# A change to a kernel

A Trainium2 kernel in Tile for eight cores. Each change is traced through the code before it is run; then its result is given, and at the end why.

## The inputs

From the reference program:

~~~python
D_MODEL = 1024
BATCH = 1
SEQ = 1024
DEPTH = 1
CTX_LEN = 256
GRID_W = 64
POOL_WIDTH = D_MODEL
POOL_GROUPS = 4
POOL_GROUP_DIM = POOL_WIDTH // POOL_GROUPS
POOL_WINDOWS = (2, 4, 8, 16)
N_HEADS = 16
QK_NOPE = 128
QK_ROPE = 64
V_DIM = 128
Q_LORA = 256
KV_LORA = 128
MLA_WIDTH = N_HEADS * V_DIM
ROPE_THETA = 10000.0
Q_BLOCK = 128
NORM_EPS = 1e-6
IN_SPLITS = (POOL_WIDTH, POOL_WIDTH, Q_LORA, KV_LORA + QK_ROPE, MLA_WIDTH, D_MODEL, D_MODEL)
IN_WIDTH = sum(IN_SPLITS)
kernel_name = "hybrid_pool_mla_prefix_dit_block"
_drawn_inputs = setup_float32
def setup_float32(seed: int = 0) -> dict:
    key = jax.random.key(0)
    ks = jax.random.split(key, 20)
    f32 = jnp.float32
    n = lambda k, shape, s: jax.random.normal(k, shape, f32) * s
    return {
        "x": n(ks[0], (BATCH, SEQ, D_MODEL), 1.0),
        "c": n(ks[1], (BATCH, D_MODEL), 1.0),
        "ctx": n(ks[2], (BATCH, CTX_LEN, D_MODEL), 1.0),
        "c_ctx": n(ks[3], (D_MODEL,), 1.0),
        "ada_w": n(ks[4], (DEPTH, D_MODEL, 3 * D_MODEL), D_MODEL ** -0.5),
        "ada_b": n(ks[5], (DEPTH, 3 * D_MODEL), 0.02),
        "norm_g": 1.0 + n(ks[6], (DEPTH, D_MODEL), 0.05),
        "w_in": n(ks[7], (DEPTH, D_MODEL, IN_WIDTH), D_MODEL ** -0.5),
        "b_gate": n(ks[8], (DEPTH, 2 * D_MODEL), 0.02),
        "w_pool": n(ks[9], (DEPTH, POOL_GROUPS, POOL_GROUP_DIM, POOL_GROUP_DIM), POOL_GROUP_DIM ** -0.5),
        "pool_scale": 1.0 + n(ks[10], (DEPTH, POOL_WIDTH), 0.1),
        "q_norm_g": 1.0 + n(ks[11], (DEPTH, Q_LORA), 0.05),
        "w_qb": n(ks[12], (DEPTH, Q_LORA, N_HEADS * (QK_NOPE + QK_ROPE)), Q_LORA ** -0.5),
        "kv_norm_g": 1.0 + n(ks[13], (DEPTH, KV_LORA), 0.05),
        "w_kvb": n(ks[14], (DEPTH, KV_LORA, N_HEADS * (QK_NOPE + V_DIM)), KV_LORA ** -0.5),
        "w_proj_pool": n(ks[15], (DEPTH, POOL_WIDTH, D_MODEL), POOL_WIDTH ** -0.5),
        "w_proj_mla": n(ks[16], (DEPTH, MLA_WIDTH, D_MODEL), MLA_WIDTH ** -0.5),
        "w_out": n(ks[17], (DEPTH, D_MODEL, D_MODEL), D_MODEL ** -0.5),
        "final_g": 1.0 + n(ks[18], (D_MODEL,), 0.05),
    }
def setup_float32(seed=0):
    import zlib
    import numpy as np
    out = dict(_drawn_inputs(seed))
    spreads = {}
    factors = {'ctx': 8.0,
     'ada_b': 4.093,
     'norm_g': 2.679,
     'b_gate': 8.0,
     'q_norm_g': 8.0,
     'kv_norm_g': 8.0}
    for name, (base, spread) in spreads.items():
        noise = np.random.default_rng([zlib.crc32(name.encode()), seed]).standard_normal(out[name].shape)
        drawn = base * np.exp(spread * noise) if base else spread * noise
        out[name] = __import__('jax').numpy.asarray(drawn.astype(out[name].dtype))
    for name, factor in factors.items():
        out[name] = (out[name] * factor).astype(out[name].dtype)
    return out
def setup_inputs():
    return {k: jnp.asarray(v).astype(jnp.bfloat16) for k, v in setup_float32(0).items()}
~~~

## The kernel

This version passes the check below.

~~~python
import contextlib
import numpy as np
from concourse import mybir
import concourse.bass as bass
from concourse.masks import make_identity
F32 = mybir.dt.float32
BF = mybir.dt.bfloat16
F16 = mybir.dt.float16
AF = mybir.ActivationFunctionType
ALU = mybir.AluOpType
AX = mybir.AxisListType
GROUPS = [list(range(8))]
SYNC = (mybir.DependencyClass.Sync, mybir.DependencyReason.DATA)
def input_shard_spec():
    cores = ("core_a", "core_b", "hbm")
    return {
        "ctx": (None, cores, None),
        "ada_w": (None, None, cores),
        "ada_b": (None, cores),
    }
def _tables():
    grid_w, half = 64, 32
    t_row = np.repeat(np.arange(16, dtype=np.float32), grid_w)
    t_col = np.tile(np.arange(grid_w, dtype=np.float32), 16)
    inv = (1.0 / (10000.0 ** (np.arange(0, half, 2, dtype=np.float32) / half))).astype(np.float32)
    ar, ac = t_row[:, None] * inv, t_col[:, None] * inv
    ang = np.concatenate([ar, ar, ac, ac], axis=-1)
    cos, sin = np.cos(ang), np.sin(ang)
    sgn = np.concatenate([-np.ones(16), np.ones(16), -np.ones(16), np.ones(16)]).astype(np.float32)
    tab = np.zeros((8, 128, 1040), np.float16)
    kt = np.concatenate([cos, sin * sgn], axis=1).astype(np.float32)
    tab[:, :, 0:128] = kt.reshape(8, 128, 128)
    for r in range(8):
        c = cos[r * 128:(r + 1) * 128].T
        s = sin[r * 128:(r + 1) * 128].T
        tab[r, :, 128:256] = np.concatenate([c, c], 0)
        tab[r, :, 256:384] = np.concatenate([s, s], 0)
    rot = np.zeros((128, 128), np.float16)
    for b in range(2):
        for seg in range(2):
            o = b * 64 + seg * 32
            for j in range(16):
                rot[o + 16 + j, o + j] = -1.0
                rot[o + j, o + 16 + j] = 1.0
    tab[:, :, 384:512] = rot
    t = np.arange(1024)
    for g, w in enumerate((2, 4, 8, 16)):
        n = np.clip(t + w // 2, 0, 1024) - np.clip(t - w // 2, 0, 1024)
        tab[:, :, 512 + g * 128:640 + g * 128] = (1.0 / n).reshape(8, 1, 128)
    tab[:, :, 1024:1040] = 1.0
    tab[0, :, 1024:1032] = 0.0
    tab[7, :, 1032:1040] = 0.0
    return tab
def kernel(tc, ins, outs):
    with contextlib.ExitStack() as es:
        E = mybir.EngineType
        es.enter_context(tc.manual_schedule(engines={E.PE, E.DVE, E.Activation, E.SP, E.Pool}))
        _body(tc, ins, outs, es)
def _body(tc, ins, outs, es):
    nc = tc.nc
    out = outs[0]
    d_tab = nc.inline_tensor(_tables(), name="t_tab")
    w_in = ins["w_in"][0].rearrange("(k p) c -> p k c", p=128)
    w_qb = ins["w_qb"][0].rearrange("(k p) c -> p k c", p=128)
    sb = es.enter_context(tc.sbuf_pool(name="sb", bufs=1))
    wp = es.enter_context(tc.sbuf_pool(name="wp", bufs=6))
    at = es.enter_context(tc.sbuf_pool(name="at", bufs=2))
    a1 = es.enter_context(tc.sbuf_pool(name="a1", bufs=1))
    psr = es.enter_context(tc.psum_pool(name="psr", bufs=1))
    es0 = contextlib.ExitStack()
    ps0 = es0.enter_context(tc.psum_pool(name="ps0", bufs=5))
    def s_tile(shape, dt, name):
        return ps0.tile(shape, dt, name=name, tag="s")
    vec = sb.tile([16, 128], BF, name="vec")
    vec1 = sb.tile([11, 128], BF, name="vec1")
    vec2 = sb.tile([11, 128], BF, name="vec2")
    def rows(ap):
        return ap.rearrange("(k p) -> k p", p=128)
    nc.sync.dma_start(out=vec[0:8, :], in_=rows(ins["c"][0]))
    nc.scalar.dma_start(out=vec[8:16, :], in_=rows(ins["c_ctx"]))
    ada = wp.tile([128, 8, 384], BF, name="ada", tag="wch")
    ada_src = ins["ada_w"][0].rearrange("(k p) c -> p k c", p=128)
    nc.sync.dma_start(out=ada[:, 0:4, :], in_=ada_src[:, 0:4, :])
    nc.scalar.dma_start(out=ada[:, 4:8, :], in_=ada_src[:, 4:8, :])
    xh = sb.tile([48, 1024], BF, name="xh")
    nc.scalar.dma_start(out=xh[0:32, :], in_=ins["ctx"][0])
    pid = nc.sync.partition_id()
    xo = sb.tile([128, 1024], BF, name="xo")
    nc.sync.dma_start(out=xo[:], in_=ins["x"][0, bass.ds(pid * 128, 128), :])
    xr = ins["x"][0].rearrange("(r p) d -> r p d", p=128)
    nc.sync.dma_start(out=xh[32:40, :], in_=xr[bass.ds((pid + 7) % 8, 1), 120:128, :].rearrange("r p d -> (r p) d"))
    nc.sync.dma_start(out=xh[40:48, :], in_=xr[bass.ds((pid + 1) % 8, 1), 0:8, :].rearrange("r p d -> (r p) d"))
    wqkv = wp.tile([128, 8, 448], BF, name="wqkv", tag="wch")
    nc.sync.dma_start(out=wqkv[:, 0:4, :], in_=w_in[:, 0:4, 2048:2496])
    idb = sb.tile([128, 128], BF, name="idb")
    make_identity(nc, idb[:])
    mhalf = sb.tile([128, 4], F32, name="mhalf")
    nc.gpsimd.memset(mhalf[:], -0.5)
    warm = sb.tile([128, 1], F32, name="warm")
    nc.scalar.activation(warm[:], mhalf[:, 0:1], AF.Tanh)
    nc.gpsimd.dma_start(out=vec1[0:8, :], in_=rows(ins["norm_g"][0]))
    nc.gpsimd.dma_start(out=vec1[8:11, :], in_=rows(ins["ada_b"][0]))
    idh = sb.tile([128, 128], F16, name="idh")
    nc.vector.tensor_copy(idh[:], idb[:])
    st = sb.tile([128, 8], F32, name="st")
    nc.vector.memset(st[:], 1.0)
    s3 = sb.tile([128, 4], F32, name="s3")
    nc.vector.memset(s3[:], 1.0)
    ones_b = sb.tile([128, 128], BF, name="ones_b")
    nc.vector.memset(ones_b[:], 1.0)
    ones_h = sb.tile([128, 128], F16, name="ones_h")
    nc.vector.memset(ones_h[:], 1.0)
    nc.gpsimd.dma_start(out=vec2[0:2, :], in_=rows(ins["q_norm_g"][0]))
    nc.gpsimd.dma_start(out=vec2[2:3, :], in_=rows(ins["kv_norm_g"][0]))
    nc.gpsimd.dma_start(out=vec2[3:11, :], in_=rows(ins["pool_scale"][0]))
    qrp = sb.tile([128, 16, 128], F16, name="qrp")
    cka = sb.tile([128, 10, 129], F16, name="cka")
    nc.gpsimd.memset(qrp[:], 0.0)
    nc.gpsimd.memset(cka[:, :, 128:129], 1.0)
    def dummies(n):
        pdm = psr.tile([128, 384], F32, name="pdm", tag="f")
        for _ in range(n):
            nc.tensor.matmul(pdm[:], lhsT=ones_b[:], rhs=ada[:, 0, :], start=True, stop=True, skip_group_check=True)
    pv = s_tile([128, 16], BF, "pv")
    nc.tensor.transpose(pv[:], vec[:], idb[0:16, 0:16])
    vc = sb.tile([128, 16], F32, name="vc")
    nc.vector.tensor_copy(vc[:], pv[:])
    th = sb.tile([128, 16], F32, name="th")
    nc.scalar.activation(th[:], vc[:], AF.Tanh, scale=0.5)
    nc.vector.tensor_scalar(th[:], th[:], 0.5, 0.5, ALU.mult, ALU.add)
    sc = sb.tile([128, 2, 8], F16, name="sc")
    nc.vector.tensor_tensor(sc[:].rearrange("p a k -> p (a k)"), th[:], vc[:], ALU.mult)
    pv1 = s_tile([128, 11], BF, "pv1")
    nc.tensor.transpose(pv1[:], vec1[:], idb[0:11, 0:11])
    vc1 = sb.tile([128, 11], F32, name="vc1")
    nc.vector.tensor_copy(vc1[:], pv1[:])
    pa = s_tile([128, 3, 2], F32, "pa")
    for hh in range(2):
        for i in range(3):
            for k in range(hh * 4, hh * 4 + 4):
                nc.tensor.matmul(pa[:, i, :], lhsT=ada[:, k, i * 128:(i + 1) * 128], rhs=sc[:, :, k],
                                 start=(k == 0 and i == 0), stop=(k == 7), skip_group_check=True)
    adm = sb.tile([128, 3, 2], F32, name="adm")
    adm_i = nc.vector.tensor_tensor(adm[:], pa[:], vc1[:, 8:11].unsqueeze(2).to_broadcast([128, 3, 2]), ALU.add)
    pv2 = s_tile([128, 11], BF, "pv2")
    nc.tensor.transpose(pv2[:], vec2[:], idb[0:11, 0:11])
    vc2 = sb.tile([128, 11], F32, name="vc2")
    ps_half = sb.tile([128, 8], F32, name="ps_half")
    dummies(5)
    junk = sb.tile([128, 1024], BF, name="junk")
    junk2 = sb.tile([48, 1024], BF, name="junk2")
    nc.scalar.activation(junk[:], xo[:], AF.Square, scale=1.0 / 32, accum_out=st[:, 0:1])
    adg = sb.tile([128, 8, 6], F32, name="adg")
    with tc.collective(replica_groups=GROUPS, shared_outs=[adg[:]], sems=1) as cc:
        inc = cc.remote_dma_broadcast_einops(adg[:], adm[:].rearrange("p a b -> p (a b)"),
                                             remote_sem=cc.sems[0], repeat="R p f -> S p R f")
        nc.vector.scalar_tensor_tensor(junk2[:], xh[:], 1.0 / 1024, xh[:], ALU.mult, ALU.mult, accum_out=st[0:48, 1:2])
        nc.vector.tensor_scalar(st[:, 0:1], st[:, 0:1], 1e-6, None, ALU.add)
        nc.gpsimd.tensor_tensor(st[:, 2:3], st[:, 0:1], mhalf[:, 0:1], ALU.pow)
        nc.vector.tensor_scalar(st[:, 1:2], st[:, 1:2], 1e-6, None, ALU.add)
        nc.gpsimd.tensor_tensor(st[:, 3:4], st[:, 1:2], mhalf[:, 0:1], ALU.pow)
        cc.wait_inc(cc.sems[0], inc, acquire=[adg[:]])
    av = adg[:].rearrange("p r (i w) -> p (r i) w", w=2)
    dgx = sb.tile([128, 128], F16, name="dgx")
    nc.vector.tensor_scalar(dgx[:], idh[:], st[:, 2:3], None, ALU.mult)
    dgh = sb.tile([48, 48], F16, name="dgh")
    nc.vector.tensor_scalar(dgh[:], idh[0:48, 0:48], st[0:48, 3:4], None, ALU.mult)
    nc.vector.tensor_copy(vc2[:], pv2[:])
    nc.vector.tensor_scalar(ps_half[:], vc2[:, 3:11], 0.5, None, ALU.mult)
    pxo = []
    for ks in ((0, 1, 2), (3, 4, 5, 6), (7,)):
        t = s_tile([128, len(ks), 128], F32, "pxo") if len(ks) > 1 else psr.tile([128, 1, 128], F32, name="pxo7", tag="sm")
        for n, k in enumerate(ks):
            nc.tensor.matmul(t[:, n, :], lhsT=xo[:, k * 128:(k + 1) * 128], rhs=dgx[:], start=True, stop=True)
            pxo.append(t[:, n, :])
    pxh = s_tile([128, 8, 48], F32, "pxh")
    for k in range(8):
        nc.tensor.matmul(pxh[:, k, :], lhsT=xh[:, k * 128:(k + 1) * 128], rhs=dgh[:], start=True, stop=True)
    def held(dma, src):
        tc.add_manual_dep(dma.ins, src.ins.name, mybir.DependencyInfo(*SYNC), reason="exchange goes first")
    held(nc.sync.dma_start(out=wqkv[:, 4:8, :], in_=w_in[:, 4:8, 2048:2496]), adm_i)
    tab = sb.tile([128, 1040], F16, name="tab")
    nc.sync.dma_start(out=tab[:], in_=d_tab[bass.ds(pid, 1)].rearrange("r p t -> (r p) t"))
    wqbt, wkvt = [], []
    for g in range(4):
        t = sb.tile([128, 2, 768], BF, name=f"wqb{g}")
        wqbt.append(t)
        t = sb.tile([128, 1024], BF, name=f"wkv{g}")
        wkvt.append(t)
    def load_g(g):
        d1 = nc.sync.dma_start(out=wqbt[g][:], in_=w_qb[:, :, g * 768:(g + 1) * 768])
        d2 = nc.sync.dma_start(out=wkvt[g][:], in_=ins["w_kvb"][0][:, g * 1024:(g + 1) * 1024])
        return [d1, d2]
    load_g(0)
    load_g(1)
    W = {}
    def load_w(nm, col, k0, dst=None, after=None, ah=0):
        t = dst if dst is not None else wp.tile([128, 8, 512], BF, name="wch", tag="wch")
        src = ins[nm][0].rearrange("(k p) c -> p k c", p=128)[:, k0:k0 + 8, col:col + 512]
        for hh in range(2):
            d = nc.sync.dma_start(out=t[:, hh * 4:(hh + 1) * 4, :], in_=src[:, hh * 4:(hh + 1) * 4, :])
            if after is not None and hh == ah:
                held(d, after)
        W[(nm, col, k0)] = t
    qan = sb.tile([128, 256], F16, name="qan")
    qaT = sb.tile([128, 2, 128], F16, name="qaT")
    qnT = sb.tile([128, 16, 128], F16, name="qnT", tag="A")
    qtT = sb.tile([128, 16, 128], F16, name="qtT")
    wkT = sb.tile([128, 16, 128], BF, name="wkT", tag="G")
    wqr = sb.tile([128, 2, 16, 64], BF, name="wqr", tag="B")
    qraw = sb.tile([128, 8, 128], F16, name="qraw", tag="D")
    rtmp = sb.tile([128, 8, 128], F16, name="rtmp", tag="E")
    ctmp = sb.tile([128, 8, 128], F16, name="ctmp", tag="F")
    bg = sb.tile([16, 128], BF, name="bg")
    bgT = sb.tile([128, 16], F32, name="bgT")
    fg = sb.tile([1, 1024], BF, name="fg")
    rot_t = tab[:, 384:512]
    def q0(g):
        hs = slice(g * 4, g * 4 + 4)
        for k in range(2):
            nc.gpsimd.tensor_copy(wqr[:, k, hs], wqbt[g][:, k, :].rearrange("p (h c) -> p h c", c=192)[:, :, 128:192])
    def qA(g, alloc, copy):
        pw = alloc([128, 4, 128], BF, "pw")
        for j in range(4):
            nc.tensor.transpose(pw[:, j, :], wkvt[g][:, j * 256:j * 256 + 128], idb[:])
        copy(wkT[:, g * 4:g * 4 + 4, :], pw[:])
    def qB(g, alloc, copy):
        pn = alloc([128, 4, 128], F32, "pn")
        for j in range(4):
            for k in range(2):
                nc.tensor.matmul(pn[:, j, :], lhsT=wqbt[g][:, k, j * 192:j * 192 + 128], rhs=qaT[:, k, :],
                                 start=(k == 0), stop=(k == 1))
        copy(qnT[:, g * 4:g * 4 + 4, :], pn[:])
    def qC(g, alloc):
        pr = alloc([128, 2, 128], F32, "pr")
        for j in range(2):
            for k in range(2):
                nc.tensor.matmul(pr[:, j, :], lhsT=wqr[:, k, g * 4 + 2 * j:g * 4 + 2 * j + 2, :].rearrange("p a c -> p (a c)"),
                                 rhs=qaT[:, k, :], start=(k == 0), stop=(k == 1))
        nc.scalar.copy(qraw[:, g * 2:g * 2 + 2, :], pr[:])
    def qD(g, alloc):
        pt = alloc([128, 4, 128], F32, "pt")
        for j in range(4):
            h = g * 4 + j
            nc.tensor.matmul(pt[:, j, :], lhsT=wkT[:, h, :], rhs=qnT[:, h, :], start=True, stop=True)
        nc.scalar.copy(qtT[:, g * 4:g * 4 + 4, :], pt[:])
    def qE_mm(g, alloc):
        gs = slice(g * 2, g * 2 + 2)
        prr = alloc([128, 2, 128], F32, "prr")
        nc.tensor.matmul(prr[:], lhsT=rot_t, rhs=qraw[:, gs, :], start=True, stop=True)
        return prr
    def qE_ev(g, prr, eng):
        gs = slice(g * 2, g * 2 + 2)
        cosb = tab[:, 128:256].unsqueeze(1).to_broadcast([128, 2, 128])
        sinb = tab[:, 256:384].unsqueeze(1).to_broadcast([128, 2, 128])
        eng.tensor_tensor(ctmp[:, gs, :], qraw[:, gs, :], cosb, ALU.mult)
        nc.vector.tensor_tensor(rtmp[:, gs, :], prr[:], sinb, ALU.mult)
        qv = qrp[:].rearrange("p (a two) t -> p a two t", two=2)
        eng.tensor_tensor(qv[0:64, gs, 0, :], ctmp[0:64, gs, :], rtmp[0:64, gs, :], ALU.add)
        eng.tensor_tensor(qv[64:128, gs, 1, :], ctmp[64:128, gs, :], rtmp[64:128, gs, :], ALU.add)
    def qE(g, alloc, eng):
        qE_ev(g, qE_mm(g, alloc), eng)
    kall = sb.tile([128, 8, 320], F16, name="kall")
    with tc.collective(replica_groups=GROUPS, shared_outs=[kall[:]], sems=1) as cc:
        AB = sb.tile([128, 2, 8, 2], F32, name="AB")
        nc.vector.scalar_tensor_tensor(AB[:, 0], av[:, 8:16, :], 1.0,
                                       vc1[:, 0:8].unsqueeze(2).to_broadcast([128, 8, 2]), ALU.add, ALU.mult)
        nc.vector.tensor_copy(AB[:, 1], av[:, 0:8, :])
        hx = sb.tile([128, 8, 176], F16, name="hx")
        for k in range(3):
            nc.vector.tensor_scalar(hx[:, k, 8:136], pxo[k], AB[:, 0, k, 0:1], AB[:, 1, k, 0:1], ALU.mult, ALU.add)
        for k in range(3, 8):
            nc.scalar.activation(hx[:, k, 8:136], pxo[k], AF.Identity, bias=AB[:, 1, k, 0:1], scale=AB[:, 0, k, 0:1])
        tmpc = sb.tile([128, 8, 48], F32, name="tmpc")
        nc.vector.tensor_tensor(tmpc[:, :, 0:32], pxh[:, :, 0:32], AB[:, 0, :, 1:2].to_broadcast([128, 8, 32]), ALU.mult)
        nc.vector.tensor_tensor(hx[:, :, 144:176], tmpc[:, :, 0:32], AB[:, 1, :, 1:2].to_broadcast([128, 8, 32]), ALU.add)
        pq = s_tile([128, 192], F32, "pq")
        for n, k in enumerate((0, 3, 1, 4, 2, 5, 6, 7)):
            nc.tensor.matmul(pq[:], lhsT=hx[:, k, 8:136], rhs=wqkv[:, k, 256:448], start=(n == 0), stop=(n == 7))
        pc = s_tile([32, 192], F32, "pc")
        for k in range(8):
            nc.tensor.matmul(pc[:], lhsT=hx[:, k, 144:176], rhs=wqkv[:, k, 256:448], start=(k == 0), stop=(k == 7))
        pqq = s_tile([128, 256], F32, "pqq")
        for k in range(8):
            nc.tensor.matmul(pqq[:], lhsT=hx[:, k, 8:136], rhs=wqkv[:, k, 0:256], start=(k == 0), stop=(k == 7))
        pay = sb.tile([128, 256], F16, name="pay")
        payc = sb.tile([32, 256], F16, name="payc")
        krr = sb.tile([128, 64], F32, name="krr")
        r3 = sb.tile([128, 3], F32, name="r3")
        nc.scalar.activation(junk[:, 0:128], pq[:, 0:128], AF.Square, scale=128 ** -0.5, accum_out=s3[:, 0:1])
        nc.vector.tensor_copy(krr[:], pq[:, 128:192])
        t1 = sb.tile([128, 64], F32, name="t1")
        t2 = sb.tile([128, 64], F32, name="t2")
        kv4 = krr[:].rearrange("p (s h j) -> p s h j", s=2, h=2)
        sn4 = tab[:, 64:128].rearrange("p (s h j) -> p s h j", s=2, h=2)
        t24 = t2[:].rearrange("p (s h j) -> p s h j", s=2, h=2)
        nc.vector.tensor_tensor(t1[:], krr[:], tab[:, 0:64], ALU.mult)
        nc.vector.tensor_scalar(s3[:, 0:1], s3[:, 0:1], 1e-6, None, ALU.add)
        nc.gpsimd.tensor_tensor(r3[:, 0:1], s3[:, 0:1], mhalf[:, 0:1], ALU.pow)
        nc.vector.tensor_tensor(t24[:, :, 0, :], kv4[:, :, 1, :], sn4[:, :, 0, :], ALU.mult)
        nc.vector.tensor_tensor(t24[:, :, 1, :], kv4[:, :, 0, :], sn4[:, :, 1, :], ALU.mult)
        nc.vector.tensor_tensor(pay[:, 128:192], t1[:], t2[:], ALU.add)
        nc.vector.tensor_copy(pay[:, 0:128], pq[:, 0:128])
        nc.scalar.activation(junk[0:32, 0:128], pc[:, 0:128], AF.Square, scale=128 ** -0.5, accum_out=s3[0:32, 1:2])
        nc.vector.tensor_scalar(s3[:, 1:2], s3[:, 1:2], 1e-6, None, ALU.add)
        nc.gpsimd.tensor_tensor(r3[:, 1:2], s3[:, 1:2], mhalf[:, 0:1], ALU.pow)
        nc.vector.tensor_copy(pay[:, 192:256], pay[:, 128:192])
        nc.scalar.copy(payc[:, 0:192], pc[:])
        nc.scalar.copy(payc[:, 192:256], payc[:, 128:192])
        nc.scalar.activation(junk[:, 0:256], pqq[:], AF.Square, scale=1.0 / 16, accum_out=s3[:, 2:3])
        dgk = sb.tile([128, 128], F16, name="dgk")
        nc.vector.tensor_scalar(dgk[:], idh[:], r3[:, 0:1], None, ALU.mult)
        nc.vector.tensor_scalar(s3[:, 2:3], s3[:, 2:3], 1e-6, None, ALU.add)
        nc.gpsimd.tensor_tensor(r3[:, 2:3], s3[:, 2:3], mhalf[:, 0:1], ALU.pow)
        dgc = sb.tile([32, 32], F16, name="dgc")
        nc.vector.tensor_scalar(dgc[:], idh[0:32, 0:32], r3[0:32, 1:2], None, ALU.mult)
        ppr = s_tile([128, 160], F32, "ppr")
        ppt = s_tile([128, 160], F32, "ppt")
        nc.tensor.matmul(ppr[:, 0:128], lhsT=pay[:, 128:256], rhs=idh[:], start=True, stop=True)
        nc.tensor.matmul(ppr[:, 128:160], lhsT=payc[:, 128:256], rhs=idh[0:32, 0:32], start=True, stop=True)
        nc.tensor.matmul(ppt[:, 0:128], lhsT=pay[:, 0:128], rhs=dgk[:], start=True, stop=True)
        nc.tensor.matmul(ppt[:, 128:160], lhsT=payc[:, 0:128], rhs=dgc[:], start=True, stop=True)
        mine = sb.tile([128, 2, 160], F16, name="mine")
        nc.scalar.copy(mine[:, 1, :], ppr[:])
        mine_i = nc.vector.tensor_scalar(mine[:, 0, :], ppt[:], vc2[:, 2:3], None, ALU.mult)
        inc = cc.remote_dma_broadcast_einops(kall[:], mine[:].rearrange("p a t -> p (a t)"),
                                             remote_sem=cc.sems[0], repeat="R p f -> S p R f")
        nc.scalar.copy(qan[:], pqq[:])
        for g in range(2):
            q0(g)
        nc.gpsimd.dma_start(out=bg[:], in_=ins["b_gate"].rearrange("a (k p) -> (a k) p", p=128))
        nc.gpsimd.dma_start(out=fg[:], in_=ins["final_g"].rearrange("(a d) -> a d", a=1))
        dgq = sb.tile([128, 128], F16, name="dgq")
        nc.vector.tensor_scalar(dgq[:], idh[:], r3[:, 2:3], None, ALU.mult)
        qA(0, s_tile, nc.vector.tensor_copy)
        pqa = s_tile([128, 2, 128], F32, "pqa")
        for j in range(2):
            nc.tensor.matmul(pqa[:, j, :], lhsT=qan[:, j * 128:(j + 1) * 128], rhs=dgq[:], start=True, stop=True)
        for j in range(2):
            nc.vector.tensor_scalar(qaT[:, j, :], pqa[:, j, :], vc2[:, j:j + 1], None, ALU.mult)
        qA(1, s_tile, nc.vector.tensor_copy)
        qB(0, s_tile, nc.scalar.copy)
        qC(0, s_tile)
        qB(1, s_tile, nc.vector.tensor_copy)
        qC(1, s_tile)
        qD(0, s_tile)
        qE(0, s_tile, nc.vector)
        qD(1, s_tile)
        qE(1, s_tile, nc.gpsimd)
        cc.wait_inc(cc.sems[0], inc, acquire=[kall[:]])
    mb = tab[:, 1024:1040].unsqueeze(1).to_broadcast([128, 8, 16])
    nc.vector.tensor_tensor(tmpc[:, :, 32:48], pxh[:, :, 32:48], AB[:, 0, :, 0:1].to_broadcast([128, 8, 16]), ALU.mult)
    nc.gpsimd.tensor_tensor(tmpc[:, :, 32:48], tmpc[:, :, 32:48], AB[:, 1, :, 0:1].to_broadcast([128, 8, 16]), ALU.add)
    nc.gpsimd.tensor_tensor(hx[:, :, 0:8], tmpc[:, :, 32:40], mb[:, :, 0:8], ALU.mult)
    nc.gpsimd.tensor_tensor(hx[:, :, 136:144], tmpc[:, :, 40:48], mb[:, :, 8:16], ALU.mult)
    load_w("w_in", 2496, 0, after=mine_i, ah=1)
    load_g(2)
    load_w("w_in", 3008, 0)
    load_w("w_in", 0, 0)
    load_g(3)
    load_w("w_in", 512, 0)
    load_w("w_in", 3520, 0)
    load_w("w_in", 1024, 0)
    wpool = sb.tile([128, 4, 2, 256], BF, name="wpool")
    nc.sync.dma_start(out=wpool[:], in_=ins["w_pool"][0].rearrange("g (k p) d -> p g k d", p=128))
    load_w("w_in", 1536, 0)
    wo = [sb.tile([128, 8, 512], BF, name=f"wo{i}") for i in range(2)]
    for i in range(2):
        load_w("w_out", 512 * i, 0, dst=wo[i])
    load_w("w_in", 4032, 0)
    for i in range(4):
        load_w("w_in", 4544 + 512 * i, 0)
    for i in range(2):
        load_w("w_proj_pool", 512 * i, 0)
    for k0 in range(2):
        for i in range(2):
            load_w("w_proj_mla", 512 * i, 8 * k0)
    kcx = sb.tile([128, 2, 2, 128], F16, name="kcx")
    kal4 = kall[:].rearrange("p r (a t) -> p a r t", a=2)
    for a in range(2):
        nc.scalar.copy(kcx[:, a].rearrange("p b t -> p (b t)").rearrange("p (r t) -> p r t", t=32),
                       kal4[:, a, :, 128:160])
    def key(a, kt):
        return kall[:, kt, a * 160:a * 160 + 128] if kt < 8 else kcx[:, a, kt - 8, :]
    es0.close()
    psS = es.enter_context(tc.psum_pool(name="psS", bufs=1, reuse_waits="tile"))
    S = psS.tile([128, 2, 10, 128], F32, name="S")
    Sbank = S[:].rearrange("p a k q -> p (a k q)")
    zT = sb.tile([128, 16, 128], BF, name="zT")
    gm2 = sb.tile([128, 16, 128], BF, name="gm2")
    gp2 = sb.tile([128, 8, 128], BF, name="gp2")
    H = {}
    def scores(h):
        for kt in (range(10) if h % 2 == 0 else (2, 3, 4, 5, 6, 7, 8, 9, 0, 1)):
            shared = (kt >= 8) if h % 2 == 0 else (kt < 2)
            for a, q in enumerate((qtT, qrp)):
                m = nc.tensor.matmul(S[:, h % 2, kt, :], lhsT=key(a, kt), rhs=q[:, h, :], start=(a == 0), stop=(a == 1), skip_group_check=True)
                if h and not shared:
                    for d in (H[h - 1]["dmax"], H[h - 1]["dsub"]):
                        tc.declare_no_dep(m.ins, d.ins, reason="other banks")
    def d_max(h):
        mx = at.tile([128, 128], BF, name="mx", tag="mx")
        d = nc.vector.tensor_reduce(mx[:], S[:, h % 2].rearrange("p k q -> p q k"), axis=AX.X, op=ALU.max)
        H[h] = dict(mx=mx, dmax=d)
        return d
    def p_maxT(h):
        pm = psr.tile([128, 128], BF, name="pm", tag="sm")
        nc.tensor.transpose(pm[:], H[h]["mx"][:], idb[:])
        nm = at.tile([128, 1], F32, name="nm", tag="nm")
        nc.vector.reduce_max(nm[:], pm[:], axis=AX.X)
        D = at.tile([128, 128], BF, name="D", tag="D")
        nc.vector.tensor_scalar(D[:], idb[:], nm[:], None, ALU.mult)
        H[h]["D"] = D
    def p_bcast(h):
        pb = psr.tile([128, 128], F32, name="pb", tag="sm")
        nc.tensor.matmul(pb[:], lhsT=ones_b[:], rhs=H[h]["D"][:], start=True, stop=True)
        mbc = at.tile([128, 128], F32, name="mbc", tag="mbc")
        nc.scalar.copy(mbc[:], pb[:])
        H[h]["mbc"] = mbc
    def d_sub(h):
        sx = at.tile([128, 10, 128], F32, name="sx", tag="sx")
        H[h]["dsub"] = nc.vector.tensor_tensor(sx[:], S[:, h % 2], H[h]["mbc"][:].unsqueeze(1).to_broadcast([128, 10, 128]), ALU.subtract)
        H[h]["sx"] = sx
        return H[h]["dsub"]
    def a_exp(h):
        P = at.tile([128, 10, 128], BF, name="P", tag="P")
        nc.scalar.activation(P[:], H[h]["sx"][:], AF.Exp, scale=192 ** -0.5)
        H[h]["P"] = P
    def p_pv(h):
        po = psr.tile([128, 129], F32, name="po", tag="po")
        for kt in range(10):
            nc.tensor.matmul(po[:], lhsT=H[h]["P"][:, kt, :], rhs=cka[:, kt, :], start=(kt == 0), stop=(kt == 9))
        H[h]["po"] = po
    def d_rcp(h):
        ri = at.tile([128, 1], F32, name="ri", tag="ri")
        nc.vector.reciprocal(ri[:], H[h]["po"][:, 128:129])
        oc = at.tile([128, 128], F16, name="oc", tag="oc")
        nc.scalar.activation(oc[:], H[h]["po"][:, 0:128], AF.Copy, scale=ri[:])
        H[h]["oc"] = oc
    def p_oT(h):
        poT = psr.tile([128, 128], F16, name="poT", tag="sm")
        nc.tensor.transpose(poT[:], H[h]["oc"][:], idh[:])
        ocT = at.tile([128, 128], F16, name="ocT", tag="ocT")
        nc.scalar.copy(ocT[:], poT[:])
        H[h]["ocT"] = ocT
    def p_wv(h):
        pz = psr.tile([128, 128], F32, name="pz", tag="sm")
        g, j = h // 4, h % 4
        nc.tensor.matmul(pz[:], lhsT=wkvt[g][:, j * 256 + 128:j * 256 + 256], rhs=H[h]["ocT"][:], start=True, stop=True)
        H[h]["pz"] = pz
    def d_z(h):
        nc.vector.scalar_tensor_tensor(zT[:, h, :], H[h]["pz"][:], 0.5, gm2[:, h, :], ALU.mult, ALU.mult)
    def f_alloc(shape, dt, name):
        return psr.tile(shape, dt, name=name, tag="f")
    def f_gate(dst, base, g):
        w = W[("w_in", base, 0)]
        box = {}
        def mm(j, k):
            def go():
                if not box:
                    box["p"] = f_alloc([128, 4, 128], F32, "pg")
                nc.tensor.matmul(box["p"][:, j, :], lhsT=w[:, k, j * 128:(j + 1) * 128], rhs=hx[:, k, 8:136],
                                 start=(k == 0), stop=(k == 7))
            return go
        def evac():
            tg = at.tile([128, 4, 128], F16, name="tg", tag="tg")
            xg = at.tile([128, 4, 128], F16, name="xg", tag="xg")
            nc.scalar.activation(tg[:], box["p"][:], AF.Tanh, scale=0.5)
            nc.scalar.copy(xg[:], box["p"][:])
            nc.gpsimd.tensor_tensor(tg[:], tg[:], xg[:], ALU.mult)
            nc.gpsimd.tensor_tensor(dst[:, g * 4:(g + 1) * 4, :], tg[:], xg[:], ALU.add)
        return [mm(j, k) for j in range(4) for k in range(8)], evac
    uT = sb.tile([128, 8, 144], F32, name="uT")
    dT = sb.tile([128, 8, 128], F16, name="dT")
    zpT = sb.tile([128, 8, 128], BF, name="zpT")
    def pool_part(g):
        src = uT[:, 2 * g:2 * g + 2, :]
        width = 144
        for lv in range(g + 1):
            step = 1 << lv
            dst = a1.tile([128, 2, 144], F32, name=f"pl{lv % 2}", tag=f"pl{lv % 2}")
            width -= step
            nc.gpsimd.tensor_tensor(dst[:, :, 0:width], src[:, :, 0:width], src[:, :, step:step + width], ALU.add)
            src = dst
        o = 8 - (1 << g)
        m = a1.tile([128, 2, 128], F32, name="plm", tag="plm")
        cb = tab[:, 512 + g * 128:640 + g * 128].unsqueeze(1).to_broadcast([128, 2, 128])
        nc.gpsimd.tensor_tensor(m[:], src[:, :, o:o + 128], cb, ALU.mult)
        nc.gpsimd.tensor_tensor(dT[:, 2 * g:2 * g + 2, :], m[:], uT[:, 2 * g:2 * g + 2, 8:136], ALU.subtract)
    def f_u(tiles):
        box = {}
        def mm(n, ct, k):
            def go():
                if not box:
                    box["p"] = f_alloc([128, len(tiles), 144], F32, "pu")
                w = W[("w_in", 512 * (ct // 4), 0)]
                c0 = (ct % 4) * 128
                nc.tensor.matmul(box["p"][:, n, :], lhsT=w[:, k, c0:c0 + 128], rhs=hx[:, k, 0:144],
                                 start=(k == 0), stop=(k == 7))
            return go
        def evac():
            nc.scalar.copy(uT[:, tiles[0]:tiles[-1] + 1, :], box["p"][:])
            for g in range(4):
                if 2 * g + 1 in tiles:
                    pool_part(g)
        return [mm(n, ct, k) for n, ct in enumerate(tiles) for k in range(8)], evac
    def f_pool(hf):
        box = {}
        def mm(j, k):
            def go():
                if not box:
                    box["p"] = psr.tile([128, 4, 128], F32, name="pp", tag="po")
                g, e = (hf * 4 + j) // 2, j % 2
                nc.tensor.matmul(box["p"][:, j, :], lhsT=wpool[:, g, k, e * 128:(e + 1) * 128], rhs=dT[:, 2 * g + k, :],
                                 start=(k == 0), stop=(k == 1))
            return go
        def evac():
            for j in range(4):
                ct = hf * 4 + j
                nc.vector.scalar_tensor_tensor(zpT[:, ct, :], box["p"][:, j, :], ps_half[:, ct:ct + 1], gp2[:, ct, :], ALU.mult, ALU.mult)
        return [mm(j, k) for j in range(4) for k in range(2)], evac
    late = {}
    def lazy(name, shape, dt, tag):
        if name not in late:
            late[name] = sb.tile(shape, dt, name=name, tag=tag)
        return late[name]
    def f_m(i):
        w = W[("w_in", 4544 + 512 * i, 0)]
        box = {}
        def mm(j, k):
            def go():
                if not box:
                    box["p"] = f_alloc([128, 4, 128], F32, "pmg")
                nc.tensor.matmul(box["p"][:, j, :], lhsT=w[:, k, j * 128:(j + 1) * 128], rhs=hx[:, k, 8:136], start=(k == 0), stop=(k == 7))
            return go
        def evac():
            thm = lazy("thm", [128, 4, 512], F16, "A")
            for j in range(4):
                nc.scalar.activation(thm[:, i, j * 128:(j + 1) * 128], box["p"][:, j, :], AF.Tanh, scale=0.5, bias=bgT[:, i * 4 + j:i * 4 + j + 1])
        return [mm(j, k) for j in range(4) for k in range(8)], evac
    def f_pp(i):
        w = W[("w_proj_pool", 512 * i, 0)]
        box = {}
        def mm(j, k):
            def go():
                if not box:
                    box["p"] = f_alloc([128, 4, 128], F32, "py")
                nc.tensor.matmul(box["p"][:, j, :], lhsT=w[:, k, j * 128:(j + 1) * 128], rhs=zpT[:, k, :], start=(k == 0), stop=(k == 7))
            return go
        def evac():
            mgp = lazy("mgp", [128, 2, 512], BF, "B")
            nc.vector.scalar_tensor_tensor(mgp[:, i, :], late["thm"][:, i, :], 1.0, box["p"][:].rearrange("p a t -> p (a t)"), ALU.add, ALU.mult)
        return [mm(j, k) for j in range(4) for k in range(8)], evac
    gbc = sb.tile([128, 1024], F32, name="gbc")
    fgb = sb.tile([128, 1024], BF, name="fgb")
    Dgs = []
    for hf in range(2):
        Dg = a1.tile([128, 4, 128], F16, name=f"Dg{hf}")
        for j in range(4):
            nc.gpsimd.tensor_scalar(Dg[:, j, :], idh[:], av[:, 16 + hf * 4 + j, 0:1], 0.5, ALU.mult, ALU.mult)
        Dgs.append(Dg)
    def po_alloc(shape, dt, name):
        return psr.tile(shape, dt, name=name, tag="po")
    def f_rows(hf):
        box = {}
        Dg = Dgs[hf]
        def go():
            box["p"] = po_alloc([128, 512], F32, "pgb")
            nc.tensor.matmul(box["p"][:], lhsT=ones_h[:], rhs=Dg[:].rearrange("p a b -> p (a b)"), start=True, stop=True)
        def evac():
            nc.scalar.copy(gbc[:, hf * 512:(hf + 1) * 512], box["p"][:])
        return [go], evac
    def f_fg(hf):
        box = {}
        def go():
            box["p"] = po_alloc([128, 512], F32, "pfg")
            nc.tensor.matmul(box["p"][:], lhsT=ones_b[0:1, :], rhs=fg[:, hf * 512:(hf + 1) * 512], start=True, stop=True)
        def evac():
            nc.scalar.copy(fgb[:, hf * 512:(hf + 1) * 512], box["p"][:])
        return [go], evac
    def qp(fn, g, *a):
        return [lambda: fn(g, po_alloc, *a)], None
    def qe(g):
        box = {}
        def go():
            box["p"] = qE_mm(g, po_alloc)
        return [go], lambda: qE_ev(g, box["p"], nc.gpsimd)
    fillers = {
        0: [f_gate(gm2, 2496, 0)],
        1: [f_gate(gm2, 3008, 1), qp(qA, 2, nc.scalar.copy)],
        2: [f_u([0, 1, 2]), qp(qB, 2, nc.scalar.copy)],
        3: [f_u([3, 4, 5]), qp(qC, 2)],
        4: [f_u([6, 7]), qp(qD, 2)],
        5: [f_gate(gm2, 3520, 2), qe(2)],
        6: [f_gate(gp2, 1024, 0), qp(qA, 3, nc.scalar.copy)],
        7: [f_gate(gp2, 1536, 1), qp(qB, 3, nc.scalar.copy)],
        8: [f_gate(gm2, 4032, 3), qp(qC, 3)],
        9: [f_m(0), qp(qD, 3)],
        10: [f_m(1), qe(3)],
        11: [f_m(2), f_pool(0)],
        12: [f_m(3), f_pool(1)],
        13: [f_pp(0), f_fg(0)],
        14: [f_pp(1), f_fg(1)],
    }
    def fgroup(s, i):
        fs = fillers.get(s, [])
        return fs[i] if i < len(fs) else ([], None)
    pm_ins = []
    def pm_mm(hs):
        for h in hs:
            for j in range(8):
                w = W[("w_proj_mla", 512 * (j // 4), 8 * (h // 8))]
                m = nc.tensor.matmul(Sbank[:, j * 128:(j + 1) * 128], lhsT=w[:, h % 8, (j % 4) * 128:(j % 4 + 1) * 128],
                                     rhs=zT[:, h, :], start=(h == 0 and j % 4 == 0), stop=(h == 15), skip_group_check=True)
                pm_ins.append(m)
                for d in ("dmax", "dsub"):
                    if d in H.get(15, {}):
                        tc.declare_no_dep(m.ins, H[15][d].ins, reason="other banks")
    def keys_rows():
        for g in range(2):
            pk = psr.tile([128, 5, 128], F16, name="pk", tag=("po", "sm")[g])
            for j in range(5):
                nc.tensor.transpose(pk[:, j, :], key(0, g * 5 + j), idh[:])
            nc.scalar.copy(cka[:, g * 5:(g + 1) * 5, 0:128], pk[:])
    pend = []
    for s in range(0, 16):
        if s < 16:
            scores(s)
        for ev in pend:
            ev()
        pend = []
        if 2 <= s:
            p_oT(s - 2)
        if s == 0:
            keys_rows()
        mm0, ev0 = fgroup(s, 0)
        mm1, ev1 = fgroup(s, 1)
        na = 8 if s == 0 else (len(mm0) * 13) // 16
        nb = na + len(mm0) // 10
        for f in mm0[:na]:
            f()
        if s == 15:
            pm_mm(range(0, 4))
        if s < 16:
            d = d_max(s)
            if s == 15:
                for m in pm_ins:
                    tc.declare_no_dep(d.ins, m.ins, reason="other banks")
        if 1 <= s <= 16:
            a_exp(s - 1)
        if s < 16:
            p_maxT(s)
        if 1 <= s <= 16:
            p_pv(s - 1)
        for f in mm0[na:nb]:
            f()
        if s < 16:
            p_bcast(s)
        if s == 0:
            f, ev = f_rows(0)
            f[0]()
            ev()
        if s == 1:
            pbg = psr.tile([128, 16], BF, name="pbg", tag="sm")
            nc.tensor.transpose(pbg[:], bg[:], idb[0:16, 0:16])
            nc.vector.tensor_scalar(bgT[:], pbg[:], 0.5, None, ALU.mult)
        for f in mm0[nb:]:
            f()
        if s == 15:
            pm_mm(range(4, 7))
        if 1 <= s <= 16:
            d_rcp(s - 1)
        for f in mm1:
            f()
        if s == 0:
            f, ev = f_rows(1)
            f[0]()
            ev()
        if 2 <= s:
            p_wv(s - 2)
        if s == 5:
            q0(3)
        if s == 1:
            q0(2)
        if s < 16:
            d = d_sub(s)
            if s == 15:
                for m in pm_ins:
                    tc.declare_no_dep(d.ins, m.ins, reason="other banks")
        if 2 <= s:
            d_z(s - 2)
        if s in (9, 10, 11, 12):
            i, kk = (s - 9) // 2, ((s - 9) % 2) * 4
            nc.gpsimd.tensor_tensor(wo[i][:, kk:kk + 4, :], wo[i][:, kk:kk + 4, :],
                                    gbc[:, i * 512:(i + 1) * 512].unsqueeze(1).to_broadcast([128, 4, 512]), ALU.mult)
        pend = [ev for ev in (ev0, ev1) if ev is not None]
    a_exp(15)
    p_oT(14)
    pm_mm(range(7, 10))
    p_pv(15)
    p_wv(14)
    d_rcp(15)
    d_z(14)
    pm_mm(range(10, 13))
    p_oT(15)
    pm_mm((13,))
    p_wv(15)
    d_z(15)
    pm_mm((14,))
    mgT = sb.tile([128, 8, 128], BF, name="mgT", tag="E")
    thm, mgp = late["thm"], late["mgp"]
    pm_mm((15,))
    sf = sb.tile([128, 4], F32, name="sf")
    py2 = []
    for i in range(2):
        t = psr.tile([128, 512], F32, name="pw2", tag=("po", "f")[i])
        nc.tensor.matmul(t[:], lhsT=idb[:], rhs=xo[:, i * 512:(i + 1) * 512], start=True, stop=False)
        py2.append(t)
    pdm = psr.tile([128, 512], F32, name="pdm", tag="sm")
    for i in range(2):
        tm = a1.tile([128, 512], BF, name=f"tm{i}")
        nc.vector.scalar_tensor_tensor(tm[:], thm[:, 2 + i, :], 1.0, Sbank[:, i * 512:(i + 1) * 512], ALU.add, ALU.mult)
        nc.vector.tensor_tensor(mgT[:, i * 4:(i + 1) * 4, :].rearrange("p a t -> p (a t)"), tm[:], mgp[:, i, :], ALU.add)
    for n in range(4):
        nc.tensor.matmul(pdm[:], lhsT=idb[:], rhs=xo[:, 0:512], start=True, stop=True, skip_group_check=True)
    for k0 in (0, 4):
        for i in range(2):
            for k in range(k0, k0 + 4):
                nc.tensor.matmul(py2[i][:], lhsT=mgT[:, k, :], rhs=wo[i][:, k, :], start=False, stop=(k == 7))
    for i in range(2):
        nc.scalar.activation(junk[:, i * 512:(i + 1) * 512], py2[i][:], AF.Square, scale=1.0 / 32, accum_out=sf[:, i:i + 1])
    nc.vector.scalar_tensor_tensor(sf[:, 2:3], sf[:, 0:1], 1e-6, sf[:, 1:2], ALU.add, ALU.add)
    nc.gpsimd.tensor_tensor(sf[:, 3:4], sf[:, 2:3], mhalf[:, 0:1], ALU.pow)
    fin = sb.tile([128, 1024], BF, name="fin", tag="F")
    for i in range(2):
        sl = slice(i * 512, (i + 1) * 512)
        nc.vector.scalar_tensor_tensor(fin[:, sl], py2[i][:], sf[:, 3:4], fgb[:, sl], ALU.mult, ALU.mult)
    for i in range(2):
        fall = wp.tile([128, 8, 512], BF, name="fall", tag="wch")
        with tc.collective(replica_groups=GROUPS, shared_outs=[fall[:]], sems=1) as cc:
            inc = cc.remote_dma_broadcast_einops(fall[:], fin[:, i * 512:(i + 1) * 512], remote_sem=cc.sems[0], repeat="R p f -> S p R f")
            cc.wait_inc(cc.sems[0], inc, acquire=[fall[:]])
        nc.sync.dma_start(out=out[0].rearrange("(r p) d -> p r d", p=128)[:, :, i * 512:(i + 1) * 512], in_=fall[:])
~~~

## The check

Each version is built for the chip and then run in the instruction-level simulator with its race detector on. The run must end, and the outputs must be finite and agree with the reference within bounds. A version can fail by a data race, a semaphore race, a deadlock, NaN or inf, wrong values, a read of memory that it has not written, or a refusal by the build. The simulator fills memory that was never written with NaN and refuses most reads of bytes that still belong to an earlier tile. Tile gives a tile its slot at its first write; tiles of one tag take their slots in the order in which the code first writes them, while other ready work may be reordered; a deadlock over slots is found when the kernel is built.

## Change 1, to the kernel above

~~~diff
--- before.py
+++ after.py
@@ -2,7 +2,9 @@
 import numpy as np
 from concourse import mybir
 import concourse.bass as bass
+from concourse.libnrt import PhysicalAddress
 from concourse.masks import make_identity
+from concourse.replica_groups import get_dma_mask_from_physical, logical_to_physical_core_id
 F32 = mybir.dt.float32
 BF = mybir.dt.bfloat16
 F16 = mybir.dt.float16
@@ -732,12 +734,22 @@
     nc.vector.scalar_tensor_tensor(sf[:, 2:3], sf[:, 0:1], 1e-6, sf[:, 1:2], ALU.add, ALU.add)
     nc.gpsimd.tensor_tensor(sf[:, 3:4], sf[:, 2:3], mhalf[:, 0:1], ALU.pow)
     fin = sb.tile([128, 1024], BF, name="fin", tag="F")
+    fall = [wp.tile([128, 8, 512], BF, name="fall", tag="wch") for _ in range(2)]
+    with tc.collective(replica_groups=GROUPS, shared_outs=[f[:] for f in fall], sems=2) as cc:
+        for i in range(2):
+            sl = slice(i * 512, (i + 1) * 512)
+            nc.vector.scalar_tensor_tensor(fin[:, sl], py2[i][:], sf[:, 3:4], fgb[:, sl], ALU.mult, ALU.mult)
+        for arm in tc.SwitchCoreId([mybir.EngineType.Pool], n=128):
+            rank = arm.logical % 8
+            first = arm.logical - rank
+            phys = [logical_to_physical_core_id(first + r) for r in range(8)]
+            masks = [get_dma_mask_from_physical(p, phys[0]) if p != phys[0] else 0xFFFF for p in phys]
+            to = PhysicalAddress.from_phys(phys[0])
+            for i in range(2):
+                cc.remote_dma(fall[i][:, rank, :], fin[:, i * 512:(i + 1) * 512], remote_sem=cc.sems[i],
+                              pid=to.pnc, routing_id=to.rid, dma_engine_mask=masks[rank])
+            if rank == 0:
+                for i in range(2):
+                    cc.wait_inc(cc.sems[i], sum(bin(m).count("1") for m in masks), acquire=[fall[i][:]])
     for i in range(2):
-        sl = slice(i * 512, (i + 1) * 512)
-        nc.vector.scalar_tensor_tensor(fin[:, sl], py2[i][:], sf[:, 3:4], fgb[:, sl], ALU.mult, ALU.mult)
-    for i in range(2):
-        fall = wp.tile([128, 8, 512], BF, name="fall", tag="wch")
-        with tc.collective(replica_groups=GROUPS, shared_outs=[fall[:]], sems=1) as cc:
-            inc = cc.remote_dma_broadcast_einops(fall[:], fin[:, i * 512:(i + 1) * 512], remote_sem=cc.sems[0], repeat="R p f -> S p R f")
-            cc.wait_inc(cc.sems[0], inc, acquire=[fall[:]])
-        nc.sync.dma_start(out=out[0].rearrange("(r p) d -> p r d", p=128)[:, :, i * 512:(i + 1) * 512], in_=fall[:])
+        nc.sync.dma_start(out=out[0].rearrange("(r p) d -> p r d", p=128)[:, :, i * 512:(i + 1) * 512], in_=fall[i][:])
~~~

### Trace

1. The hunks, in order.
- Imports: `PhysicalAddress`, `get_dma_mask_from_physical` and `logical_to_physical_core_id`. No buffer is touched.
- `fall` becomes a list of two `[128, 8, 512]` BF tiles, tag `wch`, pool `wp` (bufs=6), both named before the exchange.
- One collective with `sems=2` and both tiles in `shared_outs` replaces two collectives with `sems=1`.
- The two `fin` writes on Vector move inside the collective.
- A `SwitchCoreId` over Pool with n=128 issues two `cc.remote_dma` per core, each to one address (`phys[0]`), with an engine mask.
- `cc.wait_inc` with `acquire` stands under `if rank == 0`.
- The two output DMAs on SP stay outside the switch and read `fall[i][:]`.

2. Slots. A `wch` tile of 8 x 512 BF takes 8 x 512 x 2 = 8192 bytes per partition. The passing code already created two `fall` tiles in this tag, so the sizes and the number of tiles are unchanged. Order of first use: `ada`, `wqkv`, then the weight chunks, the last four being `w_proj_mla`, then `fall[0]` and `fall[1]`.
Does naming both together make a slot cycle? With six slots, the two new tiles need the slots of the sixth-last and fifth-last earlier tiles, which are the two `w_proj_pool` chunks if allocation goes in turn. Those are read by `f_pp(0)` and `f_pp(1)` in rounds 13 and 14. Neither reader needs `fall`. All six prior chunks have their last read before `fin` exists. No cycle.

3. The `fin` writes. For i=0 the slice is 0:512, for i=1 it is 512:1024. Operands: `py2[i]` in PSUM as the one PSUM tensor, `sf[:, 3:4]` as an SBUF pointer scalar, `fgb[:, sl]` in SBUF. Output is SBUF. That is the same instruction as before. The Trainium skill's PSUM page allows one tensor input from PSUM on Vector, and there is one. `fin` reuses tag `F`, last held by `ctmp`, whose final read is in `qE_ev(3)`, long before. Closed.

4. Pool and its operands. `cc.remote_dma` reads `fin`, which is SBUF, and writes `fall`, also SBUF. No PSUM operand reaches Pool. The source is `[128, 512]` and the destination `fall[i][:, rank, :]` is `[128, 512]`, so the shapes agree. Pool's previous compute instruction is the `pow` into `sf[:, 3:4]`, which feeds the Vector writes of `fin`; Pool then needs `fin`. The chain Pool, Vector, Pool has no back edge.

5. The switch by hand.
- `arm.logical` = 0: rank 0, first 0, `to` = physical core of logical 0, mask `masks[0]` = 0xFFFF. It sends its own rows to `fall[i][:, 0, :]` on itself.
- `arm.logical` = 3: rank 3, first 0, mask from `get_dma_mask_from_physical(phys[3], phys[0])`, destination `fall[i][:, 3, :]` on core 0.
- `arm.logical` = 7: rank 7, destination `fall[i][:, 7, :]` on core 0.
- `arm.logical` = 127: rank 7, first 120, same pattern in another group.
On core 0 the eight middle indices 0..7 are each written once per half, so core 0's `fall[0]` and `fall[1]` are complete: 8 blocks of 512 columns.

6. Semaphore counts. Core 0's `cc.sems[i]` receives one transfer from each of eight senders. `sum(bin(m).count("1") for m in masks)` counts the engines of all eight masks. Self contributes 16; each other sender contributes the bits of its own mask.
Can the wait pass early? The Trainium skill's DMA page says that each participating engine posts its +1 after its own data, and only the full count means all has landed. The wait is for the full sum, and each half has its own semaphore, so increments of half 1 cannot fill the wait of half 0. If a masked transfer posts one increment per masked engine, the target is exact. Whether the builder's `remote_dma` does that lies outside the printed lines. No mismatch can be shown.

7. Do senders reach core 0 before its slots are free? Both tiles are listed in `shared_outs`, as in the passing collectives, and that is the printed mechanism for readiness. How it treats single-destination sends is in unprinted code; the printed lines give no contrary order. Senders 1..7 raise nothing on their own `cc.sems`, and they wait on nothing, so no core hangs on a missing increment.

8. Who writes `fall` on cores 1..7? Before, the line was `cc.remote_dma_broadcast_einops(fall[:], ..., repeat="R p f -> S p R f")`: every core's block went to every core, and `cc.wait_inc(..., acquire=[fall[:]])` ran on every core. Now the only writes are the `cc.remote_dma` lines, and every one has `pid=to.pnc, routing_id=to.rid` with `to` built from `phys[0]`. On core 3, in both trips, the written bytes are core 0's. The local `fall[0]` and `fall[1]` of core 3 receive zero blocks out of eight each. The same holds for cores 1, 2 and 4 to 7.

9. Who reads it there? `nc.sync.dma_start(out=..., in_=fall[i][:])` stands after the collective and outside every arm, with no test of the rank. Core 3's SP executes it for i=0 and i=1 and reads 128 x 8 x 512 elements each time.
Might an `acquire` or a wait stand in for the write? `cc.wait_inc(... acquire=[fall[i][:]])` is under `if rank == 0`, so core 3 executes no acquire. Might the read be harmless because the bytes were once written? They held weight chunks, under other tile names. Under the name `fall` core 3 has no write before the read, which is precisely a read of unwritten memory or of an earlier tile's bytes.

10. Might the result still count as good? Core 0's output is built from full data: row block r comes from `fall[i][:, r, :]`, matching `"(r p) d -> p r d"`. The change would be sound for a caller who looks at core 0 alone and a simulator that tolerates the other reads. Nothing printed restricts the check to core 0, and the check names the refused read separately from comparing values. If the reads were allowed, cores 1..7 would store weights or fill data as `out`, giving wrong values or NaN there.

11. Weighing. Slots, shapes, engine legality, the `fin` chain and core 0's destination cover close. The masked increment count stays open but consistent. The fault that needs no particular schedule is the SP read of `fall` on cores 1..7, which nobody writes. It is met at the first output DMA on those cores, before any comparison of values. The forecast is a refused read of unwritten or stale tile bytes; the main doubt is whether the check looks only at core 0's result and lets the other cores' reads pass.

Verdict before the run: it reads memory that it has not written, or goes out of bounds (chance of passing: 37 in 100).

### Result

The version read memory that it had not written, or went out of bounds.

~~~text
concourse.bass_interp.WorkerFailure: Worker process crashed during simulation: 2 (exit code 1), 3 (exit code 1), 4 (exit code 1), 5 (exit code 1), 6 (exit code 1), 7 (exit code 1), 8 (exit code 1)
Worker 2 raised RuntimeError: Attempt to read data for sbuf tensor fall_2318 (id: 279) accessed memory that's potentially conflicting with
- wch_495 (line 200, id: 85)
(The other workers' errors are in this exception's `raised`, and on stderr.)
~~~

## Trying a fix

Steps 8 and 9 found it. The crashed workers are 2 to 8, seven of eight, matching the seven cores that no `cc.remote_dma` targets. On worker 2 the read of `fall_2318` met bytes of `wch_495`. The output DMAs must run only on the gathering core.

~~~diff
--- before.py
+++ after.py
@@ -752,4 +752,6 @@
                 for i in range(2):
                     cc.wait_inc(cc.sems[i], sum(bin(m).count("1") for m in masks), acquire=[fall[i][:]])
-    for i in range(2):
-        nc.sync.dma_start(out=out[0].rearrange("(r p) d -> p r d", p=128)[:, :, i * 512:(i + 1) * 512], in_=fall[i][:])
+    for arm in tc.SwitchCoreId([mybir.EngineType.SP], n=128):
+        if arm.logical % 8 == 0:
+            for i in range(2):
+                nc.sync.dma_start(out=out[0].rearrange("(r p) d -> p r d", p=128)[:, :, i * 512:(i + 1) * 512], in_=fall[i][:])
~~~

Only rank 0 now reads `fall`, after the join of the first switch, where the read waits for the largest announced count. Cores 1 to 7 keep no reader of bytes that nobody wrote. The new risks are a check that also wants `out` from those cores, arms left empty in the SP switch, and a masked increment count that the crash may have hidden. The first weighs most. Chance of passing: 60 in 100.

The patched version passed the check.

The run confirms that, with the SP reads of `fall` confined to rank 0, the check passes, empty arms and masked counts included; it was not run on a chip. The patch cures the fault. It gives up the store of `out` on the other seven cores, which had no gathered data. "The output DMAs must run only on the gathering core" is too strong: sending all eight blocks to every core would also supply the reads.

## Why change 1 failed

For most reads, bytes under a new tile name must be written on the same core before they are read there; the rule comes from the message and the stated check. Before the change the broadcast wrote all eight blocks on every core, and `acquire` made each core's read wait for them. A wait supplies no bytes. On a chip (not run) the read would likely return old weights on the seven cores without harming core 0's result.

The trace in hindsight. Steps 8 and 9 decided it. Step 7 is false in "they wait on nothing": readers of `fall` after the join wait for the largest announced count, which the join pads on the other cores. Step 9's "core 3 executes no acquire" distinguishes nothing, since `wait_inc` executes nothing on core 0 either; its conclusion stands. Step 8 makes the same slip where it says that `cc.wait_inc` "ran on every core" before the change: it was declared on every core, and the later uses of `fall` waited. Step 6 left the increments per masked transfer open, and step 7 the readiness of the receiver; both rested on unprinted builder code. The patched version keeps both, and the simulator accepts them. The runs also settle the doubt of steps 10 and 11: the check refuses the reads on the other cores, but passes when those cores store nothing to `out` at all.

To carry over. When a broadcast is narrowed to sends that reach one core, list for each of the other cores who writes the receive tile and which later instruction outside the rank test still reads it. A declared wait or its padding at the join is not a write.
